# A change to a kernel

A Trainium2 kernel in Tile. Each change is traced through the code before it is run; then its result is given, and at the end why.

## The inputs

From the reference program:

~~~python
D_MODEL = 1024
BATCH = 1
SEQ = 512
DEPTH = 1
D_CONV = 512
CONV_K = 3
N_HEADS = 8
HEAD_DIM = 64
D_ATTN = N_HEADS * HEAD_DIM
N_IDX_HEADS = 8
IDX_DIM = 64
TOPK_MAX = 256
Q_BLOCK = 128
N_BUCKETS = 32
MAX_EXACT = 16
MAX_DISTANCE = 128
D_FF = -(-8 * D_MODEL // (3 * 256)) * 256
EPS = 1e-6
PROJ_SIZES = (
    D_CONV, D_CONV, D_CONV,
    D_ATTN, HEAD_DIM, HEAD_DIM,
    N_IDX_HEADS * IDX_DIM, IDX_DIM,
    N_IDX_HEADS,
    D_MODEL, D_MODEL,
)
N_PROJ = int(sum(PROJ_SIZES))
PROJ_SPLITS = [int(v) for v in np.cumsum(PROJ_SIZES)[:-1]]
QK_NOPE_DIM = 64
QK_ROPE_DIM = 32
V_HEAD_DIM = 64
Q_LORA_RANK = 384
KV_LORA_RANK = 256
ROPE_BASE = 10000.0
QK_DIM = QK_NOPE_DIM + QK_ROPE_DIM
ATTN_WIDTH = N_HEADS * V_HEAD_DIM
CONV_CHANNELS = 512
CONV_KERNEL = 31
N_GROUPS = 4
EXPERTS_PER_GROUP = 8
TOP_K_IN_GROUP = 2
D_EXPERT = 128
SPLIT_POINTS = tuple(int(v) for v in np.cumsum([Q_LORA_RANK, KV_LORA_RANK, QK_ROPE_DIM, 2 * CONV_CHANNELS]))
def setup_inputs(seed=0):
    out = dict(first_inputs(seed))
    for name, value in second_inputs(seed + 1).items():
        if name != "x":
            out[name + "_2"] = value
    return out
def setup_inputs(seed=0):
    import zlib
    import numpy as np
    out = dict(_drawn_inputs(seed))
    spreads = {}
    factors = {'b_gate': 8.0,
     'g_ffn': 3.578,
     'ada_b_2': 3.328,
     'norm1_g_2': 8.0,
     'norm2_g_2': 5.184,
     'q_norm_g_2': 8.0,
     'kv_norm_g_2': 8.0,
     'conv_b_2': 8.0,
     'conv_ln_g_2': 8.0,
     'conv_ln_b_2': 8.0,
     'router_group_b_2': 8.0,
     'router_expert_b_2': 7.902,
     'final_norm_g_2': 2.764}
    for name, (base, spread) in spreads.items():
        noise = np.random.default_rng([zlib.crc32(name.encode()), seed]).standard_normal(out[name].shape)
        drawn = base * np.exp(spread * noise) if base else spread * noise
        out[name] = __import__('jax').numpy.asarray(drawn.astype(out[name].dtype))
    for name, factor in factors.items():
        out[name] = (out[name] * factor).astype(out[name].dtype)
    return out
~~~

## The kernel

This version passes the check below. Parts that the changes do not touch are left out, as marked.

~~~python
import math
from contextlib import ExitStack
from itertools import chain
import numpy as np
import concourse.bass as bass
import concourse.tile as tile
from concourse import mybir
F32 = mybir.dt.float32
F32R = mybir.dt.float32r
I32 = mybir.dt.int32
ACT = mybir.ActivationFunctionType
ALU = mybir.AluOpType
AX = mybir.AxisListType
PSUM = bass.MemoryType.PSUM
P = 128
S = 512
D = 1024
NB = 4
DB = 8
EPS = 1e-6
NEG = -1e30
FB = 22
NG = 16 + 8
NL = 4
TAP = (0, 0, 0, 2, 2, 5, 5, 8)
G0 = 2
G1 = (1, 1, 1, 1, 1, 1, 1, 1, 1, 1, 1, 1, 1, 1, 0, 0)
NW = 9
NE0 = 3
NE1 = 7
FUR = 10
FLY = 3
ADA = (0, 0, 1, 1, 1, 2, 2, 1), 16
EXA = (0, 0, 1, 1)
EXP = (1, 0, 0, 1, 1, 1, 1, 0)
NE2 = NW // 3
NE3 = 2
BF16 = mybir.dt.bfloat16
def tile_blocks(W, cols, K, mc):
    W = W[:, cols]
    M = W.shape[1] // P
    return np.ascontiguousarray(
        W.reshape(K, P, M // mc, mc, P).transpose(2, 1, 3, 0, 4))
def fcol(v):
    return np.ascontiguousarray(v.reshape(-1, P).T)
def rel_bucket_np(n):
    n = np.maximum(n, 0)
    large = 16 + (np.log(np.maximum(n, 1).astype(np.float32) / np.float32(16))
                  / np.float32(math.log(8)) * np.float32(16)).astype(np.int32)
    return np.where(n < 16, n, np.minimum(large, 31))
V1 = {}
_o = 0
for _n, _w in [("g_mix", 8), ("b_gate", 16), ("conv_w", 12), ("g_ffn", 8), ("g_final", 8)]:
    V1[_n] = _o
    _o += _w
NV1 = _o
V2 = {}
_o = 0
for _n, _w in [("norm1_g", 8), ("norm2_g", 8), ("q_norm_g", 3), ("kv_norm_g", 2), ("conv_w", 124),
               ("conv_b", 4), ("ln_g", 4), ("ln_b", 4), ("c", 8), ("ada_b", 48)]:
    V2[_n] = _o
    _o += _w
NV2 = _o
def arrays(i):
    a = {}
    cat = np.concatenate
    a["xT"] = np.ascontiguousarray(i["x"][0].T.reshape(DB, P, S).transpose(1, 0, 2))
    W = i["w_in"][0]
    r = np.arange
    idx = cat([r(2688, 2752), r(2688, 2752), r(2176, 2688), r(2048, 2112),
# ... lines 71 to 94 left out
    W = i["w_in_2"][0]
# ... lines 96 to 105 left out
    for h in range(8):
        o = 96 * h
        cols.append(cat([r(o, o + 96), r(o + 80, o + 96), r(o + 64, o + 80)]))
    a["w_uq"] = tile_blocks(i["w_uq_2"][0], cat(cols), 3, 2)
    kv = i["w_ukv_2"][0]
    a["w_uk"] = tile_blocks(kv, cat([r(128 * h, 128 * h + 64) for h in range(8)]), 2, 4)
    a["w_uv"] = np.ascontiguousarray(
        kv[:, cat([r(128 * h + 64, 128 * h + 128) for h in range(8)])].reshape(2, P, 512).transpose(1, 0, 2))
    a["w_oa"] = tile_blocks(i["w_o_attn_2"][0], r(D), 4, 2)
    a["w_co"] = tile_blocks(i["w_conv_out_2"][0], r(D), 4, 2)
    a["w_o2"] = tile_blocks(i["w_out_2"][0], r(D), DB, 1)
    a["ada"] = np.ascontiguousarray(
# ... lines 118 to 137 left out
    cst[:, 128:256] = 1.0 / D
    cst[:, 640:768] = np.where(r(P)[None, :] <= r(P)[:, None], 0.0, NEG)
    cst[:, 768:896] = r(P)[:, None] < r(P)[None, :]
    a["cst"] = cst
    mc = np.zeros((P, 216), np.float32)
    mc[:, 0:8] = 8.0 - r(8)
    mc[:, 8:40] = 128.0 * (r(32) // 16 * 8 + r(32) % 8) + 64.0 * (r(32) // 8 % 2)
    tok = r(P)[:, None] + P * r(NB)[None, :]
    mc[:, 40:48] = np.stack([tok, S - tok], 2).reshape(P, 8)
    mc[:, 48:64] = r(16)
    mc[:, 64:88] = r(NG)
    mc[:, 88:216] = r(P)
    a["moec"] = mc
    inv = (np.float32(10000.0) ** (-r(0, 32, 2, dtype=np.float32) / np.float32(32))).astype(np.float32)
    rc = np.zeros((P, 4), np.float32)
    rc[64:, 0] = np.tile(inv, 4)
    rc[64:96, 1] = 0.25
    rc[64:96, 2] = np.float32(math.pi / 2)
    rc[64:, 3] = 1.0
    rc[96:112, 3] = -1.0
    a["rc"] = rc
    oh = np.zeros((32, 640), np.float32)
    d = 511 - r(640)
    oh[rel_bucket_np(d), r(640)] = 1.0
    a["oh"] = oh
    return a
def build(tc, A, out, taps=None):
    nc = tc.nc
    ctx = ExitStack()
    E = ctx.enter_context
    kpool = E(tc.tile_pool(name="kp", bufs=1))
    dram = E(tc.tile_pool(name="dr", bufs=1, space=bass.MemoryType.DRAM))
    wpool = E(tc.tile_pool(name="w", bufs=1))
    psp = E(tc.tile_pool(name="ps", bufs=1, space=PSUM))
    lpool_cm = tc.tile_pool(name="l", bufs=1, side="right")
    lpool = lpool_cm.__enter__()
    epool_cm = tc.tile_pool(name="e", bufs=1)
    epool = epool_cm.__enter__()
    V, G = nc.vector, nc.gpsimd
    TT, STT, TS = V.tensor_tensor, V.scalar_tensor_tensor, V.tensor_scalar
    act = nc.scalar.activation
    mm = nc.tensor.matmul
    keep = tc.keep_in_program_order
    BUFS = {"b": 33, "t": 7, "c": 38}
    LATE = {"h", "x", "ah", "v", "cc", "m2", "q2"}
    EARLY = {"xg", "q", "sc", "mk", "cv", "e", "p", "mA", "hid", "rt", "yc", "lat", "qn", "kn", "kp", "k", "u"}
    late = []
    def blk(name, dt=F32):
        if late:
            return late[0].tile([P, S], dt, tag="t", bufs=3, name=name)
        pool, tag = (lpool, "b") if name in LATE else (epool, "c") if name in EARLY else (lpool, "t")
        return pool.tile([P, S], dt, tag=tag, bufs=BUFS[tag], name=name)
    def psum(tag, name=None):
        return psp.tile([P, S], F32, tag=tag, bufs={"mm": 3, "lg": 2, "tp": 2, "po": 1}[tag],
                        name="p" + (name or tag))
    def raw_tile(name="raw", dt=F32):
        return wpool.tile([P, D], dt, tag="w", bufs=NW, name=name)
    def f(t):
        return t.bitcast(F32)
    def const(name, shape, dt=F32, src=None):
        t = kpool.tile(list(shape), dt, name=name)
        nc.sync.dma_start(t, A[name] if src is None else src)
        return t
    vec = const("vec1", (P, NV1))
    cst = kpool.tile([P, 896], F32, name="cst")
    ident, ones, cmask = cst[:, 0:128], cst[:, 128:256], cst[:, 256:768]
    one1 = kpool.tile([P, P], F32, name="one1")
    G.memset(one1, 1.0)
    def vcol(n, j, w=1):
        o = V1[n] + j
        return vec[:, o:o + w]
    def vcol2(n, j, w=1):
        o = V2[n] + j
        return vec2[:, o:o + w]
    def split(v, hi, lo, scale=None, eng=None):
        if scale is None:
            act(hi, v, ACT.Copy)
            (eng or V).tensor_tensor(lo, v, f(hi), ALU.subtract)
        else:
            act(hi, v, ACT.Copy, scale=scale)
            STT(lo, v, scale, f(hi), ALU.mult, ALU.subtract)
    def pair_of(name):
        return blk(name, F32R), blk(name, F32R)
    def spill(t):
        d = dram.tile([P, S], F32, name="spill%d" % len(spills))
        spills.append(d)
        nc.sync.dma_start(d, t)
        return d
    spills = []
    def fetch(d, name):
        t = blk(name)
        nc.sync.dma_start(t, d)
        return t
    def wload(src, n):
        raw = raw_tile()
        nc.sync.dma_start(raw[:, :n], src)
        return raw
    def wsplit(raw, n, eng=None):
        wh, wl = raw_tile("wh", F32R), raw_tile("wl", F32R)
        act(wh[:, :n], raw[:, :n], ACT.Copy)
        (eng or G).tensor_tensor(wl[:, :n], raw[:, :n], f(wh[:, :n]), ALU.subtract)
        return wh, wl
    def mm3(ps, wh, wl, o, K, xs, M=P, first=True, last=True):
        n = 3 * K
        j = 0
        for w, i in ((wh, 0), (wh, 1), (wl, 0)):
            for k in range(K):
                mm(ps, w[:, o + k * M:o + (k + 1) * M], xs[k][i],
                   start=(first and j == 0), stop=(last and j == n - 1))
                j += 1
    def dense(name, K, xs, evac, src=None, m0=0, lead=0, eng=None, raws=None,
              loaded=None):
        src = A[name] if src is None else src
        C, _, mc = src.shape[:3]
        c0 = lead // mc
        if lead:
            ws, pss = [], []
            for c in range(c0):
                raw = raws[c] if raws else wload(src[c].rearrange("p m k c -> p (m k c)"), mc * K * P)
                if loaded:
                    loaded(c, raw)
                w = wsplit(raw, mc * K * P, eng)
                for j in range(mc):
                    ws.append((*w, j * K * P))
                    pss.append(psum("mm", name))
            yield
            for k in range(K):
                for (wh, wl, o), ps in zip(ws, pss):
                    o += k * P
                    mm(ps, wh[:, o:o + P], xs[k][0], start=(k == 0), stop=False)
                    mm(ps, wh[:, o:o + P], xs[k][1], start=False, stop=False)
                    mm(ps, wl[:, o:o + P], xs[k][0], start=False, stop=(k == K - 1))
            yield
            for m, ps in enumerate(pss):
                evac(m0 + m, ps)
                yield
        for c in range(c0, C):
            w = src[c].rearrange("p m k c -> p (m k c)")
            if K <= DB:
                raw = wload(w, mc * K * P)
                if loaded:
                    loaded(c, raw)
                wh, wl = wsplit(raw, mc * K * P)
                for j in range(mc):
                    ps = psum("mm", name)
                    mm3(ps, wh, wl, j * K * P, K, xs)
                    evac(m0 + c * mc + j, ps)
                    yield
            else:
                ps = psum("mm", name)
                for k0, k1 in ((0, 6), (6, K)):
                    n = (k1 - k0) * P
                    wh, wl = wsplit(wload(w[:, k0 * P:k1 * P], n), n)
                    mm3(ps, wh, wl, 0, k1 - k0, xs[k0:k1], first=(k0 == 0), last=(k1 == K))
                evac(m0 + c, ps)
                yield
    def go(g, between=None):
        for i, _ in enumerate(g):
            if between:
                between(i)
    def rsqrt4(v, new, out=None):
        u, y = new(), new()
        TS(y.bitcast(I32), v.bitcast(I32), -0.5, float(0x5F3759DF), ALU.mult, ALU.add)
        for n in range(3):
            TT(u, v, y, ALU.mult)
            STT(u, u, -0.5, y, ALU.mult, ALU.mult)
            STT(y if n < 2 or out is None else out, u, 1.5, y, ALU.add, ALU.mult)
        return y if out is None else out
    def four(name="r4"):
        return kpool.tile([P, NB], F32, tag="r4", bufs=12, name=name)
    def spread(r4, out=None):
        dg = blk("s")
        ps = psum("tp", "spread")
        for b in range(NB):
            o = slice(b * P, (b + 1) * P)
            TS(dg[:, o], ident, r4[:, b:b + 1], None, ALU.mult)
            mm(ps[:, o], one1, dg[:, o])
        out = blk("s") if out is None else out
        act(out, ps, ACT.Copy)
        return out
    def rstd_of(ms, scale=1.0, out=None):
        a = four()
        TS(a, ms[:, :NB], scale, EPS, ALU.mult, ALU.add)
        return spread(rsqrt4(a, four), out)
    class Ssq:
        def __init__(self, eng=None):
            self.acc, self.eng = None, eng or V
        def add(self, t, scale=1.0):
            if self.acc is None:
                self.acc = blk("acc")
                act(self.acc, t, ACT.Square, scale=scale)
            else:
                sq = blk("sq")
                act(sq, t, ACT.Square, scale=scale)
                self.eng.tensor_tensor(self.acc, self.acc, sq, ALU.add)
        def done(self):
            ps = psum("tp", "ssq")
            for b in range(NB):
                mm(ps[:, b:b + 1], self.acc[:, b * P:(b + 1) * P], ones[:, 0:1])
            return ps
    x = [blk("x") for _ in range(DB)]
    first = []
    for k in range(DB):
        nc.sync.dma_start(x[k], A["xT"][:, k])
        if k in (0, 2, 4):
            first.append(wload(A["w_qk"][k // 2].rearrange("p m k c -> p (m k c)"), D))
    nc.sync.dma_start(cst[:, :256], A["cst"][:, :256])
    nc.sync.dma_start(cst[:, 256:], A["cst"][:, 256:])
    xg = []
    for k in range(DB):
        a = pair_of("xg")
        split(x[k], *a, scale=vcol("g_mix", k))
        xg.append(a)
    ik, kk, iqs, qs = [], [], [], []
    NDEF = 5
    g = dense("w_qk", DB, xg, lambda m, ps: ev_qk(m, ps), src=A["w_qk"][0:NDEF], lead=3, eng=V, raws=first)
    next(g)
    ssq = Ssq(G)
    for k in range(DB):
        ssq.add(x[k])
    r = rstd_of(ssq.done())
    next(g)
    h = []
    def norm_h():
        for k in range(DB):
            t = blk("t")
            STT(t, x[k], vcol("g_mix", k), r, ALU.mult, ALU.mult)
            a = pair_of("h")
            split(t, *a, eng=G if k % 2 else V)
            h.append(a)
    def ev_qk(m, ps):
# ... lines 369 to 372 left out
        if m in (0, 5):
            s = 1.0 if m == 0 else 0.125
            a = pair_of("q")
            (ik if m == 0 else kk).append(a)
            split(ps, *a, scale=s)
            return
        for j in range(2):
            d, p = blk("q", F32R), ps[64 * j:64 * j + 64]
            (iqs if m < 5 else qs).append(d)
            act(d[0:64], p, ACT.Copy)
            TT(d[64:128], p, f(d[0:64]), ALU.subtract)
    next(g)
    next(g)
    norm_h()
    go(g)
    g = dense("w_qk", DB, h, ev_qk, src=A["w_qk"][NDEF:], m0=NDEF)
    wh, wl = wsplit(wload(A["w_vi"].rearrange("p k c -> p (k c)"), 576), 576)
    ps = psum("mm", "vi")
    mm3(ps[:72], wh, wl, 0, DB, h, M=72)
    vi = blk("t")
    act(vi[:72], ps[:72], ACT.Copy)
    ps = psum("tp")
    for b in range(NB):
        nc.tensor.transpose(ps[:, b * 72:(b + 1) * 72], vi[:72, b * P:(b + 1) * P], ident[:72, :72])
    vih = kpool.tile([P, NB, 64], F32R, name="vih")
    vil = kpool.tile([P, NB, 64], F32R, name="vil")
    iw = kpool.tile([P, NB, 8], F32, name="iw")
    pv = ps[:, :288].rearrange("p (b c) -> p b c", b=NB)
    act(vih, pv[:, :, 0:64], ACT.Copy)
    TT(vil, pv[:, :, 0:64], f(vih), ALU.subtract)
    TS(iw, pv[:, :, 64:72], float(8 ** -0.5 * 64 ** -0.5), None, ALU.mult)
    sc, mk = {}, {}
    def score(b, i):
        W = (b + 1) * P
        if i == 0:
            sc[b] = blk("sc")
        acc = sc[b][:, :W]
        ps = psum("lg", "score")
        lq = iqs[i][:, b * P:(b + 1) * P]
        mm(ps[:, :W], lq, ik[0][0][:, :W], start=True, stop=False)
        mm(ps[:, :W], lq, ik[0][1][:, :W], start=False, stop=True)
        rl = blk("rl")
        act(rl[:, :W], ps[:, :W], ACT.Relu)
        STT(acc, rl[:, :W], iw[:, b, i:i + 1], cmask[:, S - W:] if i == 0 else acc, ALU.mult, ALU.add)
    def topk(b, j):
        W = (b + 1) * P
        acc = sc[b][:, :W]
        m8 = kpool.tile([P, 8], F32, name="m8", tag="m8", bufs=2)
        keep(V.max(m8, acc))
        keep(V.match_replace(acc, m8, acc, -3e38))
        if j == 15:
            mk[b] = blk("mk", F32R)[:, :W]
            TS(mk[b], acc, -2e38, NEG, ALU.is_gt, ALU.mult)
    class Tasks:
        def __init__(self, *ts):
            self.ts = list(ts)
        def run(self, n):
            for fn, *a in self.ts[:n]:
                fn(*a)
            del self.ts[:n]
    scores = Tasks(*[(score, b, i) for b in range(1, NB) for i in range(8)])
    scores.run(4)
    go(g, lambda i: scores.run(4))
    scores.run(99)
    tops = Tasks(*[(topk, b, j) for j in range(16) for b in range(1, NB)])
    identr = kpool.tile([P, P], F32R, name="identr")
    V.tensor_copy(identr, ident)
    mk[0] = kpool.tile([P, P], F32R, name="mk0")
    V.tensor_copy(mk[0], cmask[:, 384:])
    oh, bs = raw_tile("oh")[:32, :640], raw_tile("bs")[:8, :640]
    nc.sync.dma_start(oh, A["oh"])
    rel = const("rel", (32, 8))
    bd = dram.tile([8, 640], F32, name="bd")
    for o, n in ((0, 512), (512, 128)):
        ps = psum("tp")
# ... lines 448 to 450 left out
    bt = dram.tile([8, P, S], F32, name="bt")
# ... lines 452 to 459 left out
    adac = kpool.tile([P, 48], F32, name="adac")
    cpad = kpool.tile([P, DB, 32], F32, name="cpad")
    G.memset(cpad, 0.0)
    act(cpad[:, :, 0], vec2[:, V2["c"]:V2["c"] + 8], ACT.Silu)
    trib = kpool.tile([P, P], BF16, name="trib")
    oneb = kpool.tile([P, P], BF16, name="oneb")
# ... lines 466 to 469 left out
    def ev_cv(m, ps):
        j, w = divmod(m, 3)
        if w == 0:
            cs["c"] = blk("t")
            act(cs["c"], ps, ACT.Copy)
        elif w == 1:
            u = blk("u")
            TT(u, ps, cs["c"], ALU.mult)
            y = blk("t")
            cw = V1["conv_w"] + 3 * j
            act(y, u, ACT.Copy, scale=vec[:, cw + 2:cw + 3])
            for s in (1, 2):
                STT(y[:, s:], u[:, :S - s], vec[:, cw + 2 - s:cw + 3 - s], y[:, s:], ALU.mult, ALU.add)
            cs["y"] = y
        else:
            y = cs["y"]
            TT(y, ps, y, ALU.mult)
            a = pair_of("cv")
            split(y, *a)
            chl.append(a)
    go(dense("w_cv", DB, h, ev_cv), lambda i: tops.run(3))
    gts = {}
    def ev_ga(m, ps):
        t = blk("g")
        act(t, ps, ACT.Sigmoid, bias=vcol("b_gate", m))
        gts[m] = t
    mA = []
    def ev_ya(m, ps):
        t = blk("mA")
        TT(t, ps, gts[m], ALU.mult)
        mA.append(t)
    ga, ya = dense("w_ga", DB, h, ev_ga), dense("w_ya", 4, chl, ev_ya)
    for _ in range(DB):
        next(ga)
        tops.run(3)
        next(ya)
        tops.run(1)
    tops.run(99)
    gd = {}
    def ev_gs(m0, bias):
        def ev(m, ps):
            t = blk("g")
            act(t, ps, ACT.Identity, bias=bias(m0 + m))
            gd[m0 + m] = spill(t)
        return ev
    def gate(m):
        g = fetch(gd[m], "g")
        act(g, g, ACT.Sigmoid)
        return g
    gb = dense("w_gb", DB, h, ev_gs(8, lambda m: vcol("b_gate", m)))
    def ada(c):
        ps = psum("lg", "ada")
        for q in range(2):
            raw = wload(A["ada"][c, :, 4 * q:4 * q + 4].rearrange("p k c -> p (k c)"), D)
            for j in range(4):
                mm(ps[32 * j:32 * j + 32, :256], cpad[:, 4 * q + j], raw[:, j * 256:(j + 1) * 256], start=(q == 0), stop=(q == 1))
        rs = blk("t")[:, :256]
        act(rs, ps[:, :256], ACT.Copy)
        pt = psum("lg", "adat")
        for j in range(2):
# ... lines 530 to 532 left out
        TT(adac[:, 2 * c:2 * c + 2], adac[:, 2 * c:2 * c + 2], vcol2("ada_b", 2 * c, 2), ALU.add)
    adas = Tasks(*[(ada, c) for c in range(24)])
    mx, nm, sm, ri = (kpool.tile([P, 8, NB], F32, name=n) for n in ("mx", "nm", "sm", "ri"))
    def softmax(h_, e, scale=1.0):
        TS(nm[:, h_], mx[:, h_], -scale, None, ALU.mult)
        for b in range(NB):
            act(e[b], e[b], ACT.Exp, scale=scale, bias=nm[:, h_, b:b + 1], accum_out=sm[:, h_, b:b + 1])
        V.reciprocal(ri[:, h_], sm[:, h_])
        for b in range(NB):
            TS(e[b], e[b], ri[:, h_, b:b + 1], None, ALU.mult)
    def head_out(j, po, hi, lo):
        r0 = 64 * j
        act(hi[r0:r0 + 64], po[:64], ACT.Copy)
        TT(lo[r0:r0 + 64], po[:64], f(hi[r0:r0 + 64]), ALU.subtract)
    ex = {}
    def logits1(h_):
# ... lines 549 to 552 left out
        for b in range(NB):
            W = (b + 1) * P
# ... lines 555 to 557 left out
            mm(ps[:, :W], lq, kk[0][1][:, :W], start=False, stop=False)
            mm(ps[:, :W], identr, mk[b], start=False, stop=True)
            V.tensor_tensor_reduce(e[b], ps[:, :W], strip[:, S - W:], 1.0, -3e38, ALU.add, ALU.max,
                                   mx[:, h_, b:b + 1])
        softmax(h_, e)
        ex[h_] = e
    ahl = []
    def values1(h_):
        e = ex.pop(h_)
        if h_ % 2 == 0:
            ahl.append(pair_of("ah"))
        po = psum("po")
        for s in range(NB):
            pt = psum("tp")
            for b in range(s, NB):
                nc.tensor.transpose(pt[:, b * P:(b + 1) * P], e[b][:, s * P:(s + 1) * P], ident)
            th, tl = pair_of("p")
            o = s * P
            split(pt[:, o:], th[:, o:], tl[:, o:])
            for j, (w, t) in enumerate(((vih, th), (vil, th), (vih, tl))):
                mm(po[:64, o:], w[:, s], t[:, o:], start=(s == 0 and j == 0),
                   stop=(s == NB - 1 and j == 2), skip_group_check=True)
        head_out(h_ % 2, po, *ahl[h_ // 2])
    logits1(0)
    for h_ in range(8):
        if h_ < 7:
            logits1(h_ + 1)
        next(gb)
        values1(h_)
        adas.run(ADA[0][h_])
    go(gb)
    mg = []
    def ev_yb(m, ps):
        t = gate(8 + m)
        TT(t, ps, t, ALU.mult)
        G.tensor_tensor(t, t, mA[m], ALU.add)
        a = pair_of("h")
        split(t, *a)
        mg.append(a)
    go(dense("w_yb", 4, ahl, ev_yb, lead=2))
    x = [fetch(A["xT"][:, k], "x") for k in range(DB)]
    ssq = Ssq()
    h = []
    def ev_o(m, ps):
        TT(x[m], ps, x[m], ALU.add)
        ssq.add(x[m])
        a = pair_of("xg")
        split(x[m], *a, scale=vcol("g_ffn", m))
        h.append(a)
    go(dense("w_o1", DB, mg, ev_o, lead=3))
    C1 = 6.28125
    C2 = 4059 * 2.0 ** -21
    C3 = 2 * math.pi - C1 - C2
    MAG = 1.5 * 2.0 ** 23
    def rope_tables():
        rt = blk("rt")
        ang, kk, q = blk("t"), blk("t"), slice(64, P)
        posb = blk("posb", I32)
        nc.sync.dma_start(posb, A["pos"].broadcast_to([P, S]))
        V.tensor_copy(rt[q], posb[q])
        TS(ang[q], rt[q], rc[q, 0:1], None, ALU.mult)
        TS(kk[q], ang[q], 1 / (2 * math.pi), rc[q, 1:2], ALU.mult, ALU.add)
        TS(kk[q], kk[q], MAG, MAG, ALU.add, ALU.subtract)
        for cc in (C1, C2, C3):
            STT(ang[q], kk[q], -cc, ang[q], ALU.mult, ALU.add)
        TS(ang[q], ang[q], rc[q, 2:3], 3.1415925, ALU.add, ALU.min)
        TS(ang[q], ang[q], -3.1415925, None, ALU.max)
        act(rt[q], ang[q], ACT.Sin)
        TS(rt[q], rt[q], rc[q, 3:4], None, ALU.mult)
        return rt
    gs1 = kpool.tile([P, 8], F32, name="gs1")
    xg = []
    s1, s2 = Ssq(G), Ssq(G)
    r = None
    for half in range(2):
        hid = []
        st = {}
        def ev_gu(m, ps):
            t = blk("t")
            if m % 2 == 0:
                TT(t, ps, r, ALU.mult)
                act(t, t, ACT.Silu)
                G.tensor_tensor(t, t, r, ALU.mult)
                st["g"] = t
            else:
                TT(t, ps, st["g"], ALU.mult)
                a = pair_of("h" if len(hid) < 9 else "hid")
                split(t, *a)
                hid.append(a)
        if half == 0:
            r = rstd_of(ssq.done(), out=blk("m2"))
        go(dense("w_gu", DB, h, ev_gu, src=A["w_gu"][half * 22:(half + 1) * 22]),
           lambda i: i % 6 == 4 and 24 - len(adas.ts) < ADA[1] and adas.run(1))
        def ev_d(m, ps):
            TT(x[m], ps, x[m], ALU.add)
            if half:
                a = pair_of("xg")
                split(x[m], *a, scale=gs1[:, m:m + 1])
                xg.append(a)
                s1.add(x[m])
                s2.add(x[m], scale=vcol("g_final", m))
        if half:
            STT(gs1, adac[:, 8:16], 1.0, vcol2("norm1_g", 0, 8), ALU.add, ALU.mult)
            TT(gs1, gs1, vcol("g_final", 0, 8), ALU.mult)
            rt = rope_tables()
        go(dense("w_dn", 11, hid, ev_d, src=A["w_dn"][half]))
    lat = []
    qn, kn = [], []
    ssl = {}
    lo_, hi_ = slice(64, 96), slice(96, P)
    kp = []
    def rope(ps, hi, lo):
        a, b = blk("t"), blk("t")
        TT(a[lo_], ps[lo_], rt[lo_], ALU.mult)
        TT(b[lo_], ps[hi_], rt[hi_], ALU.mult)
        G.tensor_tensor(a[lo_], a[lo_], b[lo_], ALU.add)
        act(hi[lo_], a[lo_], ACT.Copy)
        G.tensor_tensor(lo[lo_], a[lo_], f(hi[lo_]), ALU.subtract)
    def ev_lat(m, ps):
        if m == 5:
            kp.extend(pair_of("kp"))
            rope(ps, *kp)
            return
        lat.append(blk("lat"))
        if m < NL:
            TT(lat[m], ps, r12, ALU.mult)
            act(lat[m], lat[m], ACT.Identity, bias=shc[:, m:m + 1])
        else:
            act(lat[m], ps, ACT.Copy)
        if m in (0, 3):
            ssl["a"] = Ssq(G)
        ssl["a"].add(lat[m])
        for last, first, scale, g, o in ((2, 0, D / 384, "q_norm_g", qn), (4, 3, D / 256, "kv_norm_g", kn)):
            if m == last:
                r = rstd_of(ssl["a"].done(), scale)
                for j in range(first, last + 1):
                    STT(lat[j], lat[j], vcol2(g, j - first), r, ALU.mult, ALU.mult)
                    a = pair_of("qn" if first == 0 else "kn")
                    split(lat[j], *a)
                    o.append(a)
    pc = psum("lg", "shift")
    shc = kpool.tile([P, NL], F32, name="shc")
    def shift(c, raw):
        for k in range(DB):
            mm(pc[:, c:c + 1], raw[:, k * P:(k + 1) * P], adac[:, k:k + 1], start=(k == 0), stop=(k == DB - 1))
        act(shc[:, c:c + 1], pc[:, c:c + 1], ACT.Copy)
    g = dense("w_lat", DB, xg, ev_lat, src=A["w_lat"][0:NL], lead=3, loaded=shift)
    next(g)
    ps1, ps2 = s1.done(), s2.done()
    t = four()
    TS(t, ps1[:, :NB], EPS, EPS * EPS, ALU.mult, ALU.add)
    TT(t, ps2[:, :NB], t, ALU.add)
    r12 = spread(rsqrt4(t, four))
    h = []
    for k in range(DB):
        t = blk("t")
        STT(t, x[k], gs1[:, k:k + 1], r12, ALU.mult, ALU.mult)
        a, b = pair_of("h")
        act(a, t, ACT.Identity, bias=adac[:, k:k + 1])
        STT(b, t, adac[:, k:k + 1], f(a), ALU.add, ALU.subtract)
        h.append((a, b))
    go(g)
    go(dense("w_lat", DB, h, ev_lat, src=A["w_lat"][NL:], m0=NL))
    r1 = rstd_of(ps1)
    xd = []
    for k in range(DB):
        STT(x[k], x[k], vcol("g_final", k), r1, ALU.mult, ALU.mult)
        xd.append(spill(x[k]))
    yc = []
    cs = {}
    taps31 = Tasks()
    def tap31(y, u, j, k):
        s = 30 - k
        w = vcol2("conv_w", 31 * j + k)
        if s == 0:
            keep(TS(y, u, w, vcol2("conv_b", j), ALU.mult, ALU.add))
        else:
            keep(STT(y[:, s:], u[:, :S - s], w, y[:, s:], ALU.mult, ALU.add))
    def ev_cv2(m, ps):
        j, w = divmod(m, 2)
        if w == 0:
            cs["s"] = blk("t")
            act(cs["s"], ps, ACT.Sigmoid)
            return
        u, y = blk("u"), blk("yc")
        TT(u, ps, cs["s"], ALU.mult)
        yc.append(y)
        taps31.ts += [(tap31, y, u, j, k) for k in range(30, -1, -1)]
    def masks():
        posb = blk("posb", I32)
        nc.sync.dma_start(posb, A["pos"].broadcast_to([P, S]))
        def parts(src, n):
            o = []
            for s, op in ((12, ALU.arith_shift_right), (4095, ALU.bitwise_and)):
                t = blk("t", I32)[:, :n]
                TS(t, src, s, None, op)
                u = blk("t")[:, :n]
                V.tensor_copy(u, t)
                o.append(u)
            return o
        kh_, kl_ = parts(posb, S)
        qh_, ql_ = parts(posc, NB)
        o = []
        for b in range(NB):
            d = blk("mk")
            TS(d, kh_, qh_[:, b:b + 1], 4096.0, ALU.subtract, ALU.mult)
            STT(d, kl_, ql_[:, b:b + 1], d, ALU.subtract, ALU.add)
            TS(d, d, 0.0, NEG, ALU.is_gt, ALU.mult)
            o.append(d)
        return o
    go(dense("w_cv2", DB, h, ev_cv2), lambda i: taps31.run(TAP[i]))
    mk = masks()
    def values_in():
        wh, wl = wsplit(wload(A["w_uv"].rearrange("p k c -> p (k c)"), 1024), 1024)
        for b in range(NB):
            ps = psum("mm", "v")
            n = 0
            for i, w in ((0, wh), (1, wh), (0, wl)):
                for k in range(2):
                    mm(ps, kn[k][i][:, b * P:(b + 1) * P], w[:, k * S:(k + 1) * S],
                       start=(n == 0), stop=(n == 5))
                    n += 1
            vh.append(pair_of("v"))
            split(ps, *vh[b])
    vh = []
    values_in()
    KQ = 96
    sc_ = KQ ** -0.5
    wk = wsplit(wload(A["w_uk"][0].rearrange("p m k c -> p (m k c)"), 1024), 1024)
    keys = {}
    qq = {}
    def ev_q(m, ps):
        a, b = pair_of("q2")
        split(ps[:64], a[:64], b[:64])
        rope(ps, a, b)
        qq[m] = (a, b)
    uq = dense("w_uq", 3, qn, ev_q)
    def logits2(h_):
        if h_ % 2 == 0:
            ps = psum("mm", "k")
            mm3(ps, *wk, h_ * P, 2, kn)
            for j in range(2):
                a, b = pair_of("k")
                split(ps[64 * j:64 * j + 64], a[:64], b[:64])
                G.tensor_copy(a[lo_], f(kp[0][lo_]))
                G.tensor_copy(b[lo_], f(kp[1][lo_]))
                keys[h_ + j] = (a, b)
        next(uq)
        q, k = qq.pop(h_), keys.pop(h_)
        e = []
        for b in range(NB):
            ps = psum("lg")
            n = 0
            for qi, ki in ((0, 0), (0, 1), (1, 0)):
                mm(ps, q[qi][:KQ, b * P:(b + 1) * P], k[ki][:KQ], start=(n == 0), stop=(n == 2))
                n += 1
            lg = blk("e")
            V.tensor_tensor_reduce(lg, ps, mk[b], 1.0, -3e38, ALU.add, ALU.max, mx[:, h_, b:b + 1])
            e.append(lg)
        softmax(h_, e, sc_)
        ex[h_] = e
    def values2(h_):
        e = ex.pop(h_)
        if h_ % 2 == 0:
            ahl.append(pair_of("ah"))
        po = psum("po")
        for s in range(NB):
            pt = psum("tp")
            for b in range(NB):
                nc.tensor.transpose(pt[:, b * P:(b + 1) * P], e[b][:, s * P:(s + 1) * P], ident)
            th, tl = pair_of("p")
            split(pt, th, tl)
            for n, (i, t) in enumerate(((0, th), (1, th), (0, tl))):
                mm(po[:64], vh[s][i][:, h_ * 64:(h_ + 1) * 64], t, start=(s == 0 and n == 0),
                   stop=(s == NB - 1 and n == 2))
        head_out(h_ % 2, po, *ahl[h_ // 2])
    cc = []
    def conv_norm():
        sy = blk("t")
        G.tensor_tensor(sy, yc[0], yc[1], ALU.add)
        G.tensor_tensor(sy, sy, yc[2], ALU.add)
        G.tensor_tensor(sy, sy, yc[3], ALU.add)
        ps = psum("tp", "ln")
        mm(ps, ones, sy)
        ssl = Ssq(G)
        for j in range(4):
            STT(yc[j], ps, -D / 512, yc[j], ALU.mult, ALU.add)
            ssl.add(yc[j])
        r = rstd_of(ssl.done(), D / 512)
        for j in range(4):
            G.tensor_tensor(yc[j], yc[j], r, ALU.mult)
            act(yc[j], yc[j], ACT.Silu, scale=vcol2("ln_g", j), bias=vcol2("ln_b", j))
            a = pair_of("cc")
            split(yc[j], *a, eng=G)
            cc.append(a)
    gates = chain(dense("w_gb2", DB, h, ev_gs(8, lambda m: 0.0)), dense("w_ga2", DB, h, ev_gs(0, lambda m: 0.0)))
    def between(n, m=8):
        for i in range(n):
            taps31.run(m)
            next(gates, None)
    ahl = []
    between(G0)
    logits2(0)
    for h_ in range(8):
        if h_ < 7:
            logits2(h_ + 1)
        between(G1[2 * h_])
        if h_ == 5:
            taps31.run(99)
            conv_norm()
        values2(h_)
        between(G1[2 * h_ + 1])
        adas.run(1)
    go(gates)
    mA, mg = [], []
    def ev_co(m, ps):
        t = blk("m2")
        TT(t, ps, gate(8 + m), ALU.mult)
        mA.append(t)
    def ev_oa(m, ps):
        g = gate(m)
        TT(g, ps, g, ALU.mult)
        G.tensor_tensor(g, g, mA[m], ALU.add)
        a = mgp.tile([P, S], F32R, tag="mg", bufs=16, name="mg"), mgp.tile([P, S], F32R, tag="mg", bufs=16, name="mg")
        split(g, *a)
        mg.append(a)
    go(dense("w_co", 4, cc, ev_co))
    epool_cm.__exit__(None, None, None)
    mx = E(tc.tile_pool(name="mx", bufs=1, reuse_waits="tile"))
    mgp_cm = tc.tile_pool(name="mg", bufs=1, reuse_waits="tile")
    mgp = mgp_cm.__enter__()
    adas.run(99)
    gs2 = kpool.tile([P, 8], F32, name="gs2")
    STT(gs2, adac[:, 32:40], 1.0, vcol2("norm2_g", 0, 8), ALU.add, ALU.mult)
    pt = psum("lg", "rows")
    nc.tensor.transpose(pt[:8, :P], adac[:, 40:48], ident)
    rt = blk("t")
    act(rt[:8, :P], pt[:8, :P], ACT.Copy)
    rowd = dram.tile([8, P], F32, name="rowd")
    nc.sync.dma_start(rowd, rt[:8, :P])
    pb = psum("lg", "rb")
    for k in range(DB):
        t = blk("t")[:, :P]
        TS(t, one1, adac[:, 24 + k:25 + k], None, ALU.mult)
        mm(pb[:, :36], t, wr[:, k], start=(k == 0), stop=(k == DB - 1))
    rb = kpool.tile([P, 36], F32, name="rb")
    TT(rb, pb[:, :36], br, ALU.add)
    TT(wr, wr, gs2.unsqueeze(2).to_broadcast([P, DB, 36]), ALU.mult)
    def we_tile(pool, n, name="we"):
        return pool.tile([P, 3 * D], F32, tag="we", bufs=n, name=name)
    def x_tile(name):
        return mx.tile([P, D], F32, tag="x", bufs=2, name=name)
    def k4(name):
        return mr.tile([P, D], F32, tag="k4", bufs=4, name=name)
    x = {}
    def fetch_x(m):
        if m < DB:
            t = x_tile("x")
            for j in range(2):
                x[m + j] = t[:, j * S:(j + 1) * S]
                nc.sync.dma_start(x[m + j], xd[m + j])
    ne = [0]
    NE = NE1 + NE2 + NE3
    loads = []
    def load(dst, src, q=None, after=None):
        d = keep((q or nc.sync).dma_start(dst, src))
        if after is not None:
            tc.add_manual_dep(d.ins, after.ins.name, mybir.DependencyInfo(
                mybir.DependencyClass.Sync, mybir.DependencyReason.DATA), reason="loads in flight")
        return d
    def expert(src, q=None, after=False):
        i = ne[0] % NE
        ne[0] += 1
        if NE1 <= i < NE1 + NE2:
            w = [raw_tile("we") for j in range(3)]
        else:
            w = we_tile(ml[0], NE3) if i >= NE1 else we_tile(mx, NE0) if i < NE0 else we_tile(mr, NE1 - NE0)
            w = [w[:, j * D:(j + 1) * D] for j in range(3)]
        for j in range(3):
            loads.append(load(w[j], src[:, j * D:(j + 1) * D], q, loads[-FLY] if after else None))
        return w
# ... lines 939 to 941 left out
    def more(n):
        for _ in range(n):
            we.append(expert(A["we"][order[len(we)]]))
    def loaded(c, raw):
        if c == 1:
            fetch_x(0)
            fetch_x(2)
        more(EXA[c])
    go(dense("w_oa", 4, ahl, ev_oa, lead=2, loaded=loaded))
    lpool_cm.__exit__(None, None, None)
    mr = E(tc.tile_pool(name="mr", bufs=1, side="right", reuse_waits="tile"))
    late.append(mr)
    htok = dram.tile([S, D], F32, name="htok")
    acc = dram.tile([S, D], F32, name="acc")
# ... lines 956 to 958 left out
    def ev_o2(m, ps):
# ... lines 960 to 968 left out
        for b in range(NB):
            o = slice(b * P, (b + 1) * P)
            act(x3t[b][:, m * P:(m + 1) * P], pt[:, o], ACT.Copy)
        if m % 4 == 3:
            o = slice((m - 3) * P, (m + 1) * P)
            for b in range(NB):
                nc.sync.dma_start(acc[b * P:(b + 1) * P, o], x3t[b][:, o])
    o2 = dense("w_o2", DB, mg, ev_o2, lead=3, loaded=lambda c, raw: more(EXP[c]))
    next(o2)
    go(o2)
    mgp_cm.__exit__(None, None, None)
    ml.append(E(tc.tile_pool(name="ml", bufs=1, reuse_waits="tile")))
    slots = dram.tile([P, NG, 3], F32, name="slots")
# ... lines 982 to 985 left out
    lgf = lgf[:, :S], lgf[:, S:]
    act(lgf[0][:36], pr[0:36], ACT.Copy)
    V.tensor_copy(lgf[1][:36], pr[64:100])
    pl = psum("tp", "logits")
# ... lines 990 to 994 left out
    for b in range(NB):
        act(x3t[b], x3t[b], ACT.Copy, scale=r4[:, b:b + 1])
        nc.sync.dma_start(htok[b * P:(b + 1) * P], x3t[b])
    for n in range(NE1 + 1, NE1 + NE2):
        we.append(expert(A["we"][order[n]]))
    small = {}
    def sm_(*shape, dt=F32):
        n = int(np.prod(shape))
        if "t" not in small or small["o"] + n > D:
            small["t"], small["o"] = ml[0].tile([P, D], F32, tag="q", bufs=3, name="q"), 0
# ... lines 1005 to 1017 left out
    def bc(t, n):
        return t.unsqueeze(len(t.shape)).to_broadcast(list(t.shape) + [n])
    def first_max(v, n, prio):
        m, oh_, c = sm_(NB), sm_(NB, n), sm_(NB)
        V.tensor_reduce(m, v, AX.X, ALU.max)
        TT(oh_, v, bc(m, n), ALU.is_equal)
        TT(oh_, oh_, prio.unsqueeze(1).to_broadcast([P, NB, n]), ALU.mult)
        V.tensor_reduce(c, oh_, AX.X, ALU.max)
        TT(oh_, oh_, bc(c, n), ALU.is_equal)
        return m, oh_
    gm, og = first_max(rl[:, :, 0:4], 4, moec[:, 4:8])
    ge, gv = sm_(NB, 4), sm_(NB)
    TT(ge, rl[:, :, 0:4], bc(gm, 4), ALU.subtract)
    act(ge, ge, ACT.Exp)
    ex = sm_(NB, 4, 8)
# ... lines 1033 to 1036 left out
    e2 = sm_(NB, 8)
    STT(e2, o1, NEG, es, ALU.mult, ALU.add)
    m2_, o2_ = first_max(e2, 8, moec[:, 0:8])
    d = sm_(NB)
    TT(d, m2_, m1, ALU.subtract)
    act(d, d, ACT.Exp)
    a12, aa = sm_(2, NB, 32), sm_(NB, 32, dt=BF16)
# ... lines 1044 to 1082 left out
    far = sm_(32)
    TT(far, ci, nx, ALU.subtract)
    TS(far, far, 64.0, 2048.0 - 64.0, ALU.mult, ALU.add)
    TT(far, far, moec[:, 8:40], ALU.subtract)
    vs, t = [], sm_(2, NB, 32)
    for q in (pos, moec[:, 8:40].unsqueeze(1).to_broadcast([P, NB, 32]),
# ... lines 1089 to 1094 left out
    sl = sm_(2, NB)
    STT(sl, vs[0], 63.5, vs[2], ALU.is_gt, ALU.mult)
    TT(sl, sl, vs[0], ALU.add)
    TT(sl, sl, vs[1], ALU.add)
# ... lines 1099 to 1115 left out
    slt = kpool.tile([P, NG, 3], F32, name="slt")
    sidx = kpool.tile([P, NG, 2], I32, name="sidx")
    def slot_index(ix, st):
        V.tensor_copy(ix[..., 0:1], st[..., 0:1])
        TS(ix[..., 1:2], st[..., 1:2], -1.0, float(S), ALU.mult, ALU.add)
    V.tensor_copy(slt, pt[:, :NG * 3].rearrange("p (g c) -> p g c", c=3))
    slot_index(sidx, slt)
    ei = kpool.tile([P, 17], I32, name="ei")
# ... lines 1124 to 1130 left out
    keep(TS(tot, ci[:, 31:32], 0.5, 0.25, ALU.mult, ALU.add))
    TS(tot, tot, MAG, MAG, ALU.add, ALU.subtract)
    TS(tot, tot, 1.0, None, ALU.max)
    V.tensor_copy(ei[:, 16:17], tot)
    gt2r = mr.tile([P, D], F32, name="gt2r")
    nc.scalar.dma_start(gt2r, rowd.rearrange("a b -> (a b)").unsqueeze(0).broadcast_to([P, D]))
    def halves(ix):
        o = []
        for j in range(2):
            t = mr.tile([P, 1], I32, tag="hx", bufs=2, name="hx")
            V.memset(t, S)
            V.tensor_copy(t[64 * j:64 * j + 64], ix[64 * j:64 * j + 64, 1:2])
            o.append(t)
        return o
    def gather(si_):
        xg = ml[0].tile([P, D], F32, tag="q", bufs=3, name="xg")
        nc.gpsimd.indirect_dma_start(
            out=xg, out_offset=None, in_=htok,
            in_offset=bass.IndirectOffsetOnAxis(ap=si_[:, 0:1], axis=0))
        return xg
    def hidden(w0, w1, xg, st):
        xt = x_tile("xt").rearrange("p (k t) -> p k t", k=DB)
        for q in range(2):
            pt = psum("tp")
            for j in range(4):
                k, o = 4 * q + j, slice(j * P, (j + 1) * P)
                nc.tensor.transpose(pt[:, o], xg[:, k * P:(k + 1) * P], ident)
                if j % 2:
                    act(xt[:, k], pt[:, o], ACT.Identity, scale=gs2[:, k:k + 1], bias=adac[:, 24 + k:25 + k])
# ... lines 1160 to 1166 left out
        hs = mr.tile([P, 2, P], F32, tag="hs", bufs=2, name="hs")
# ... lines 1168 to 1170 left out
    def down(w0, w1, hs, dst):
        pt = psum("tp")
        nc.tensor.transpose(pt[:, :P], hs[:, 1], ident)
        ht = mr.tile([P, P], F32, tag="ht", bufs=2, name="ht")
# ... lines 1175 to 1185 left out
    def further(p):
        wx = []
        for j in range(2):
            ev = nc.sync.value_load(ei[0:1, bass.ds(2 * p + j, 1)], min_val=0, max_val=31)
            wx.append(expert(A["we"][bass.ds(ev, 1)].rearrange("o p n -> p (o n)")))
        return wx
    AHEAD = 2
    seq = list(range(FUR)) + [16] + list(range(FUR, 16))
    xgs, hss, wes = {}, {}, {}
    def weights(i):
        g = seq[i]
        if g == 16:
            wes[i] = further(0)
            return
        for n in (2 * g, 2 * g + 1):
            if n >= len(we):
                we.append(expert(A["we"][order[n]], after=True))
        wes[i] = we[2 * g], we[2 * g + 1]
# ... lines 1204 to 1207 left out
    for i in range(18):
        if i + AHEAD < 17:
            xgs[i + AHEAD] = gather(sidx[:, seq[i + AHEAD]])
        if i < 17:
            weights(i)
            hss[i] = hidden(*wes[i], xgs.pop(i), slt[:, seq[i]])
        if i:
            g = seq[i - 1]
            down(*wes.pop(i - 1), hss.pop(i - 1), halves(sidx[:, 16]) if g == 16 else [sidx[:, g, 1:2]])
    keep(nc.sync.dma_start(slots, slt))
    gfr = ml[0].tile([P, D], F32, tag="q", bufs=3, name="gfr")
    nc.scalar.dma_start(gfr, A["gfin"].broadcast_to([P, D]))
    npr = nc.values_load(ei[0:1, 16:17], min_val=1, max_val=8)
    with tc.For_i(1, npr) as p:
        st = mr.tile([P, 3], F32, name="lsl")
        nc.sync.dma_start(st, slots[:, bass.ds(16 + p, 1)].rearrange("p o c -> p (o c)"))
        ix = mr.tile([P, 2], I32, name="lix")
# ... lines 1225 to 1227 left out
    for b in range(0, NB, 2):
        ms = mr.tile([P, 2], F32, tag="ms", bufs=2, name="ms")
# ... lines 1230 to 1238 left out
        r = rsqrt4(ms, lambda: mr.tile([P, 2], F32, tag="rs1", bufs=4, name="rs1"))
# ... lines 1240 to 1243 left out
def kernel(**inputs):
    import concourse.bacc as bacc
    from concourse.bass_utils import run_bass_kernel_spmd
    nc = bacc.Bacc("TRN2", target_bir_lowering=False, num_devices=1)
    arrs = arrays({n: np.asarray(v) for n, v in inputs.items()})
    args = {n: nc.dram_tensor("in_" + n, a.shape, mybir.dt.from_np(a.dtype), kind="ExternalInput").ap()
            for n, a in arrs.items()}
    out = nc.dram_tensor("out_0", (S, D), F32, kind="ExternalOutput").ap()
    with tile.TileContext(nc, schedule_with_timeline_sim=True) as tc:
        build(tc, args, out)
    r = run_bass_kernel_spmd(nc, [{"in_" + n: a for n, a in arrs.items()}], core_ids=[0])
    return r.results[0]["out_0"].reshape(1, S, D)
~~~

## The check

Each version is built for the chip and then run in the instruction-level simulator with its race detector on. The run must end, and the outputs must be finite and agree with the reference within bounds. A version can fail by a data race, a semaphore race, a deadlock, NaN or inf, wrong values, a read of memory that it has not written, or a refusal by the build. The simulator fills memory that was never written with NaN and refuses most reads of bytes that still belong to an earlier tile. Tile gives a tile its slot at its first write; tiles of one tag take their slots in the order in which the code first writes them, while other ready work may be reordered; a deadlock over slots is found when the kernel is built.

## Change 1, to the kernel above

~~~diff
--- before.py
+++ after.py
@@ -178,9 +178,9 @@
     act = nc.scalar.activation
     mm = nc.tensor.matmul
     keep = tc.keep_in_program_order
-    BUFS = {"b": 33, "t": 7, "c": 38}
-    LATE = {"h", "x", "ah", "v", "cc", "m2", "q2"}
-    EARLY = {"xg", "q", "sc", "mk", "cv", "e", "p", "mA", "hid", "rt", "yc", "lat", "qn", "kn", "kp", "k", "u"}
+    BUFS = {"b": 17, "t": 7, "c": 54}
+    LATE = {"x", "ah", "m2"}
+    EARLY = {"h", "v", "cc", "q2", "xg", "q", "sc", "mk", "cv", "e", "p", "mA", "hid", "rt", "yc", "lat", "qn", "kn", "kp", "k", "u"}
     late = []
     def blk(name, dt=F32):
         if late:
~~~

### Trace

1. The diff in order.
 - `BUFS` takes tag "b" (lpool, right side) from 33 to 17 slots and tag "c" (epool) from 38 to 54; "t" stays at 7.
 - `LATE` keeps "x", "ah", "m2".
 - `EARLY` gains "h", "v", "cc", "q2", so those tiles come from tag "c". A slot is `[P, S]` at 4 bytes, 2 KiB per partition. No PSUM tag, shape or index is edited.

2. Does the space still fit? 33+7+38 = 78 slots before, 17+7+54 = 78 after. epool and lpool are open together, so their total is unchanged; mx and mg open after the larger epool has closed. No refusal follows.

3. Is a moved tile read after `epool_cm.__exit__`? h is last read by the last of the 16 `gates` outputs, v by `values2`, q2 by `logits2`, cc by `go(dense("w_co", 4, cc, ev_co))`. That line stands just before the exit, so no stale read arises.

4. Tag "b" at 17: x 8, ah 8 and the `out=blk("m2")` tile make 17; later ah 8 and m2 8 make 16. It suffices.

5. Tag "c", first block. xg 16, h 16 and ten q tiles for m = 0 to 4 give 42. In the head loop: h 16, q 10 (kk, qs), mk 3, mA 8, e 6, p 2 = 45. Feed-forward: 16 "xg" inputs plus 11 hid pairs = 38; the second half's hid tiles wait only for the first half's `w_dn`, which needs no "c" slot. Latent stage: xg 16, h 16, rt 1, lat 3, qn 6, and one more lat = 43. All fit in 54.

6. Tag "c", second attention, on entry to `logits2(0)`. Long-lived: h 16 (until all 16 `gates` outputs), rt 1, qn 6 and kn 4 (until the last `w_uq`/`w_uk` use), kp 2, mk 4, v 8 = 41. Taps: `TAP` sums to 22 and `between(G0)` adds 16, so 38 of 124. u0 is free after 31; u1, u2, u3 are live, yc0 and yc1 are written: 5. Sum 46.

7. `logits2(0)`: k 4 and q2 2 bring 52, leaving two for four e tiles. Is that already stuck? "lg" has 2 banks. e0 and e1 take the two slots and free both banks, so the matmuls for b = 2 and 3 run. Those are the last readers of q2(0) and key 0, so four slots return. Head 0 passes: 46 + key 1 (2) + e(0) 4 = 52.

8. `logits2(1)` precedes `values2(0)` in the code. `next(uq)` writes q2(1), 2 slots: 54, full. Four e(1) tiles come next. Which slots can return early?
 - u1: taps 39 to 62 need only u1 and yc1, so reordering them frees one slot. yc2 is first written at tap 63, after e(1) in the tag's order, so u2 and u3 stay.
 - q2(1) and key 1: released by the b = 3 matmul, which needs its "lg" bank, hence e(1)[0] and e(1)[1] both written. Only one slot exists; e(1)[1] has none.
 - e(0): its last readers are the transposes for s = 3 in `values2(0)`. "tp" has 2 banks, so s = 2 waits for `split(pt, th, tl)`, and those "p" tiles are first written after e(1). Blocked.
 - v: needed by `values2`, blocked behind the same p tiles.

9. Can gates run ahead and release h? Two ran in `between(G0)`; 14 remain. "mm" has 3 banks, taken in code order. Gates 3 and 4 (head 0) can run. Then `logits2(2)` takes one bank for "k" and one for uq; their evacuations write k and q2 tiles ordered after e(1), so both banks stay held. Gates 5 and 6 pass through the third bank, then uq of `logits2(3)` occupies it. From gate 7 on nothing runs, so h keeps 16 slots. qn, kn, kp and rt stay for the same reason.

10. Did the former split avoid this? There tag "c" held 25 long-lived less v and h: rt 1, qn 6, kn 4, kp 2, mk 4 = 17, plus 5, key 2, e 8 = 32, with p 2 = 34, within 38. q2 and v sat in "b", and cc merely waited for h there, with the last gates ahead of any blocked "mm" evacuation holding all banks. The moved tags put v and q2 in front of e and p, with only 16 added slots, all taken by h.

11. Ranking: no race, stale read or space fault was found. The cycle is e(1)[1] awaiting a "c" slot, with every releaser behind a first write ordered after e(1) or behind a bank that e(1)[1] must free. Even with u1 released early it stands, so the forecast is a slot deadlock found at the build.

Verdict before the run: it deadlocks (chance of passing: 6 in 100).

### Result

The version deadlocked.

~~~text
DeadlockException: Deadlock detected!
Tile plg_7081 (needed by I-7082, InstMatmult from kernel.py::812) is waiting for a slot of tag 'lg' of pool 'ps' (bufs=2); all of that tag's slots are held by plg_7069, plg_7075.
Tile e_7073 (needed by I-7074, InstCustomDveAnt from kernel.py::815) is waiting for a slot of tag 'c' of pool 'e' (bufs=54); all of that tag's slots are held by e_7018, e_7024, e_7030, e_7036, h_6109, h_6110, h_6115, h_6116, h_6121, h_6122, h_6127, h_6128, h_6133, h_6134, h_6139, h_6140, h_6145, h_6146, h_6151, h_6152, k_6981, k_6982, kn_6403, kn_6404, kn_6408, kn_6409, kp_6443, kp_6444, mk_6810, mk_6814, mk_6818, mk_6822, q2_7058, q2_7059, qn_6276, qn_6277, qn_6281, qn_6282, qn_6286, qn_6287, rt_5550, u_6633, u_6704, u_6781, v_6839, v_6840, v_6850, v_6851, v_6861, v_6862, v_6872, v_6873, yc_6 [cut]
Tile ptp_7173 (needed by I-7174, InstMatmult from kernel.py::827) is waiting for a slot of tag 'tp' of pool 'ps' (bufs=2); all of that tag's slots are held by ptp_7149, ptp_7161.
Tile pw_gb2_7450 (needed by I-7451, InstMatmult from kernel.py::245) is waiting for a slot of tag 'mm' of pool 'ps' (bufs=3); all of that tag's slots are held by pk_7262, pw_gb2_7356, pw_uq_7287.
Tile raw_7486 (needed by I-7487, InstDMACopy from kernel.py::233) is waiting for a slot of tag 'w' of pool 'w' (bufs=9); all of that tag's slots are held by raw_7243, raw_7249, raw_7480, wh_6878, wh_7283, wh_7446, wl_6879, wl_7284, wl_7447.
If the tiles on a line above must be live at the same time, raise bufs= for their tag or give some of them another tag.
  line 1252, in kernel: with tile.TileContext(nc, schedule_with_timeline_sim=True) as tc:
~~~

## Trying a fix

Step 8 found it: `e_7073`, head 1's first e tile, lacks a slot in "c". The printed holders, before the cut, include e 4, h 16, v 8. Eight v tiles must leave; "b" has room there, since x is spilled, leaving only ah.

~~~diff
--- before.py
+++ after.py
@@ -180,6 +180,6 @@
     keep = tc.keep_in_program_order
     BUFS = {"b": 17, "t": 7, "c": 54}
-    LATE = {"x", "ah", "m2"}
-    EARLY = {"h", "v", "cc", "q2", "xg", "q", "sc", "mk", "cv", "e", "p", "mA", "hid", "rt", "yc", "lat", "qn", "kn", "kp", "k", "u"}
+    LATE = {"x", "ah", "m2", "v"}
+    EARLY = {"h", "cc", "q2", "xg", "q", "sc", "mk", "cv", "e", "p", "mA", "hid", "rt", "yc", "lat", "qn", "kn", "kp", "k", "u"}
     late = []
     def blk(name, dt=F32):
~~~

"c" then keeps 33 long-lived tiles; at an even head, u and yc 5, k 4, q2 2 and two heads' e 8 make 52 of 54, and q2 returns before p. At `conv_norm`, kn, kp and u are gone, so cc fits. In "b", v 8 and ah 8 make 16 of 17; m2 follows v's last use. Space totals are unchanged. The remaining risk is an unprinted tile or a holder miscounted. Chance of passing: 90 in 100.

The patched version passed the check.

The pass confirms that "c" and "b" now suffice, though the patched version was not run on a chip. The patch cures the fault for the check, with no ordering added; it gives up the move of v, while h, cc and q2 stay moved. "Eight v tiles must leave" is too strong: by the try's own count two of the 54 slots stay spare, so eight is not shown to be the least number. "Step 8 found it" is not exact either: step 8 named head 1's second e tile as the one without a slot, and `e_7073` is the first. The 52 and 16 are counts from the code, not printed by the run.

## Why change 1 failed

The deciding rule comes from the check's terms: tiles of one tag are first written in code order, so a tag has to hold every tile whose last reader waits on the next first write or on a later one in that tag. Before the change h, v and q2 sat in "b", and the overlap of two heads needed at most 34 of the 38 slots of "c", or 36 with one pair of p tiles: an even head has k 4, where step 10 counts an odd head with key 2.

On a chip. The build stops while the instructions are being ordered, so no program exists and nothing reaches a chip.

The trace in hindsight. Step 8 decided it: the ring through e, "lg", "tp" and the later p tiles is real, but it closed one e tile sooner.

False in steps 8 and 11: "so reordering them frees one slot", "Only one slot exists; e(1)[1] has none" and "e(1)[1] awaiting". Three u tiles were still held, so that slot had not come back, and e(1)[0] already waited.

False in step 9: "Gates 5 and 6 pass through the third bank". By order `pw_gb2_7356` is likely gate 5; it still holds a bank while `pw_gb2_7450` waits. So "then uq of `logits2(3)` occupies it" is false too. The trace left out `adas.run(1)`: its `blk("t")` tile needs an "lg" result and precedes gate 5's tile in tag "t".

False in step 10: "25 long-lived less v and h". Step 6's 41 less 24 is 17, the number that step 10 then uses.

To carry over. When tiles move between slot tags, add up the live tiles of the receiving tag at their widest overlap, here that of two loop trips. Where the sum exceeds the slots, check that enough holders are released before the next first write, with their last readers waiting neither on that write nor on a later one in that tag.
